# A change to a kernel

A Trainium2 kernel in raw Bass. Each change is traced through the code before it is run; then its result is given, and at the end why.

## The inputs

From the reference program:

~~~python
D_MODEL = 2048
BATCH = 1
SEQ = 256
DEPTH = 2
D_MIX = D_MODEL
RET_HEADS = 4
RET_DIM = D_MIX // 4
RET_HEAD_DIM = RET_DIM // RET_HEADS
RET_CHUNK = 128
ROPE_BASE = 10000.0
HG_HEADS = 4
HG_DIM = D_MIX // 4
HG_HEAD_DIM = HG_DIM // HG_HEADS
HG_CHUNK = 64
M_DIM = D_MIX - RET_DIM - HG_DIM
M_HEAD_DIM = 64
M_HEADS = M_DIM // M_HEAD_DIM
M_GROUPS = 2
M_STATE = 128
M_CONV = 4
M_CHUNK = 128
M_CONV_DIM = M_DIM + 2 * M_GROUPS * M_STATE
D_FF = 4 * D_MODEL
DEEPNORM_ALPHA = (2 * DEPTH) ** 0.25
DEEPNORM_BETA = (8 * DEPTH) ** -0.25
LN_EPS = 1e-5
RMS_EPS = 1e-6
N_ADA = 6
IN_SPLITS = (RET_DIM, RET_DIM, RET_DIM, RET_DIM,
             HG_DIM, HG_DIM, HG_DIM, HG_DIM,
             M_DIM, M_CONV_DIM, M_HEADS)
IN_COLS = 4 * RET_DIM + 4 * HG_DIM + M_DIM + M_CONV_DIM + M_HEADS
kernel_name = "hymba_style_ret_hgrn2_ssd_deepnorm_adaln"
_drawn_inputs = setup_inputs
def setup_inputs(seed: int = 0) -> dict:
    key = jax.random.key(seed)
    ks = jax.random.split(key, 20)
    f32 = jnp.float32
    nrm = lambda k, shp, s: jax.random.normal(k, shp, f32) * s
    dt0 = jnp.exp(jax.random.uniform(ks[12], (DEPTH, M_HEADS), f32, math.log(1e-3), math.log(1e-1)))
    return {
        "x": nrm(ks[0], (BATCH, SEQ, D_MODEL), 1.0),
        "c": nrm(ks[1], (BATCH, D_MODEL), 1.0),
        "positions": jnp.tile(jnp.arange(SEQ, dtype=jnp.int32)[None], (BATCH, 1)),
        "lb_logits": nrm(ks[2], (DEPTH, HG_DIM), 0.1),
        "w_in": nrm(ks[3], (DEPTH, D_MODEL, IN_COLS), D_MODEL ** -0.5),
        "w_out": nrm(ks[4], (DEPTH, D_MIX, D_MODEL), D_MIX ** -0.5 * DEEPNORM_BETA),
        "w_ada": nrm(ks[5], (DEPTH, D_MODEL, N_ADA * D_MODEL), 0.3 * D_MODEL ** -0.5),
        "b_ada": nrm(ks[6], (DEPTH, N_ADA * D_MODEL), 0.02),
        "ln_g": 1.0 + nrm(ks[7], (DEPTH, 2, D_MODEL), 0.02),
        "ln_b": nrm(ks[8], (DEPTH, 2, D_MODEL), 0.02),
        "hg_norm_w": 1.0 + nrm(ks[9], (DEPTH, HG_DIM), 0.02),
        "m_conv_w": nrm(ks[10], (DEPTH, M_CONV, M_CONV_DIM), M_CONV ** -0.5),
        "m_conv_b": nrm(ks[11], (DEPTH, M_CONV_DIM), 0.02),
        "m_dt_bias": dt0 + jnp.log(-jnp.expm1(-dt0)),
        "m_a_log": jnp.log(jax.random.uniform(ks[13], (DEPTH, M_HEADS), f32, 1.0, 16.0)),
        "m_d": 1.0 + nrm(ks[14], (DEPTH, M_HEADS), 0.02),
        "m_norm_w": 1.0 + nrm(ks[15], (DEPTH, M_DIM), 0.02),
        "w1": nrm(ks[16], (DEPTH, D_MODEL, D_FF), D_MODEL ** -0.5),
        "w2": nrm(ks[17], (DEPTH, D_FF, D_MODEL), D_FF ** -0.5 * DEEPNORM_BETA),
    }
def setup_inputs(seed=0):
    import zlib
    import numpy as np
    out = dict(_drawn_inputs(seed))
    spreads = {}
    factors = {'lb_logits': 5.962, 'hg_norm_w': 8.0, 'm_conv_b': 5.687, 'm_d': 8.0, 'm_norm_w': 7.327}
    for name, (base, spread) in spreads.items():
        noise = np.random.default_rng([zlib.crc32(name.encode()), seed]).standard_normal(out[name].shape)
        drawn = base * np.exp(spread * noise) if base else spread * noise
        out[name] = __import__('jax').numpy.asarray(drawn.astype(out[name].dtype))
    for name, factor in factors.items():
        out[name] = (out[name] * factor).astype(out[name].dtype)
    return out
~~~

## The kernel

This version passes the check below. Parts that the changes do not touch are left out, as marked.

~~~python
import math
from contextlib import ExitStack
import numpy as np
import concourse.bass as bass
from concourse import mybir
ALU = mybir.AluOpType
ACT = mybir.ActivationFunctionType
AX = mybir.AxisListType
F32 = mybir.dt.float32
F32R = mybir.dt.float32r
BF16 = mybir.dt.bfloat16
I32 = mybir.dt.int32
ds = bass.ds
P = 128
D = 2048
SEQ = 256
DEPTH = 2
KT = D // P
DFF = 4 * D
IN_COLS = 6672
UW = 1024
RAW_SLOTS, W_SLOTS, ADR_SLOTS = 9, 6, 3
# ... lines 23 to 30 stand in the diff
ADA_LAG = 5
NPASS = 25
NUNIT = NPASS * KT
FF0 = 9
TAIL, LAST_TAIL = 4, 6
H_AT = {0: 0, 1: 1, 2: 2, 4: 3, 6: 4, 8: 5, 10: 6, 12: 7}
RES_AT = {4: (0, 0), 5: (0, 1), 7: (1, 0), 8: (1, 1), 10: (2, 0), 11: (2, 1), 14: (3, 0), 15: (3, 1)}
BY_POOL = [[], []]
GROUPS = 4
ALPHA = (2 * DEPTH) ** 0.25
# ... lines 41 to 47 stand in the diff
ADA_AT = [{}, {}]
ADA_DUE = [{due: q for q, _, due in plan} for plan in ADA_PLAN]
for plan, at_ in zip(ADA_PLAN, ADA_AT):
    for q_, n0, due in plan:
# ... lines 52 to 60 left out
K_ID, K_TRI, K_DG = 0, 128, 128 + 384
# ... lines 62 to 90 left out
def hybrid_trunk(nc, x, c, positions, lb_logits, w_in, w_out, w_ada, b_ada, ln_g, ln_b, hg_norm_w,
                 m_conv_w, m_conv_b, m_dt_bias, m_a_log, m_d, m_norm_w, w1, w2, consts, out):
    with ExitStack() as ctx:
        place = {"at": (nc.sbuf_base + 63) // 64 * 64}
        def sb(name, shape, dt=F32, at=None):
            size = int(np.prod(shape[1:])) * (2 if dt == BF16 else 4)
            if at is None:
                at = place["at"]
                place["at"] += (size + 31) // 32 * 32
            t = nc.alloc_sbuf_tensor_at(name, shape, dt, offset=at)
            return t
        base = place["at"]
        X = sb("X", [P, 2, D])
# ... lines 104 to 115 left out
        ACC = sb("ACC", [P, UW])
        K = sb("K", [P, K_KEEP])
# ... lines 118 to 123 left out
        CT = sb("CT", [P, KT])
# ... lines 125 to 129 left out
        SC = sb("SC", [P, 2, KT])
        SH = sb("SH", [P, 2, KT])
# ... lines 132 to 149 left out
        DTC = sb("DTC", [P, 2, 2, 16])
# ... lines 151 to 158 left out
        def W(name, kb, shape, dt=F32):
            return sb(name, shape, dt, at=w_at + kb * KB)
# ... lines 161 to 201 left out
        TM[3] = TM[2]
        HJ = W("HJ", 0, [P, P])
        LNG = W("LNG", 8, [P, D])
        GB = W("GB", 16, [P, D])
# ... lines 206 to 212 stand in the diff
        LMs = sb("LMs", [P, 1024], at=t2l_at + 12 * KB)
        FREQ = W("FREQ", 12, [P, 64])
        POSI = sb("POSI", [P, 2], I32, at=w_at + 13 * KB)
        POSF = W("POSF", 14, [P, 2])
# ... lines 217 to 223 left out
        PS = ctx.enter_context(nc.psum_tensor("PS", [P, 8, 512], F32))
        PB = [PS[:, i, :] for i in range(8)]
        class Signal:
            def __init__(self, name, per=0, first=0):
                self.sem = ctx.enter_context(nc.semaphore(name))
                self.per, self.first = per, first
            def at(self, layer, count):
                return self.first + layer * self.per + count
# ... lines 232 to 240 left out
        ada_sum = Signal("ada_sum", 12, 4)
        ada_cols = Signal("ada_cols", 12, 4)
# ... lines 243 to 250 left out
        hT_tx = Signal("hT_tx", 32)
# ... lines 252 to 329 left out
        pro_T = Signal("pro_T")
        pro_pt = Signal("pro_pt")
        pro_act = Signal("pro_act")
        pro_c = Signal("pro_c")
        pro_cT = Signal("pro_cT")
# ... lines 335 to 340 stand in the diff
        order = {e: Signal(f"{e}_order") for e in ("act", "dve", "pool")}
        class Order:
            def __init__(self, eng, sig):
                self.eng, self.sig, self.n = eng, sig, 0
# ... lines 345 to 358 left out
        ones = K[:, K_TRI + P:K_TRI + P + 1]
# ... lines 360 to 368 left out
        turned = [q for q, _, due in sorted(ADA_PLAN[0], key=lambda x: x[2]) if q % 12 // 2 not in (2, 5)
                  and due not in (50, 92)]
        def width(p):
            return 528 if p == 3 else UW
        def bank(p, b):
            return PB[4 * (p % 2) + b]
        def work(p, b):
            return PB[4 * (1 - p % 2) + b]
# ... lines 377 to 383 left out
            return ff_sum.at(layer, 8 * g - 4 + 2 * (a + 1))
        def is_gate(q):
            return q % 12 // 2 in (2, 5)
        def cols_at(layer, q):
# ... lines 388 to 394 stand in the diff
        def ada_arrived(a):
            return ada_in[adr_slot(a)].sem, 16 * ((a - 64) // ADR_SLOTS + 1)
        def ada_added(a):
            return 2 + len(BY_VECTOR) + a - 64 + 1
        def pro_slot(a):
            if a >= PRO_ROUNDS * PRO_SLOTS:
                i = (a - PRO_ROUNDS * PRO_SLOTS) % (PRO_SLOTS - RAW_SLOTS)
                rounds = PRO_ROUNDS + (a - PRO_ROUNDS * PRO_SLOTS) // (PRO_SLOTS - RAW_SLOTS) + 1
                return RAW2[:, i, :], raw2_in[i].sem, 16 * rounds
            i, rounds = a % PRO_SLOTS, a // PRO_SLOTS + 1
            if i < RAW_SLOTS:
# ... lines 406 to 420 stand in the diff
            before = sum(u <= n for u in BY_POOL[layer])
            if by_pool(layer, n):
                return lo_pool.sem, lo_pool.at(layer, before)
            return lo_done.sem, lo_done.at(layer, n + 1 - before)
# ... lines 425 to 430 left out
        def unit_width(n):
            return width(n // KT) if n < FF0 * KT else UW
        def bc(ap, shape):
            return ap.broadcast_to(shape)
        block = ctx.enter_context(nc.Block())
        @block.sync
        def _(sp):
            def ada_load(a):
                q, k = divmod(a, 16)
                if a >= 64 + ADR_SLOTS:
                    sp.wait_ge(ada_mac.sem, ada_added(a - ADR_SLOTS))
                row, col = ADA_SEQ[q] // 12 * D + k * P, ADA_SEQ[q] % 12 * UW
                sp.dma_start(ADR[:, adr_slot(a), :], w_ada_r[row:row + P, col:col + UW]
                             ).then_inc(ada_in[adr_slot(a)].sem, 16)
            def raw_load(layer, n, src):
                slot = raw_slot(layer, n)
                if layer == 0 and n < RAW_SLOTS:
                    sp.wait_ge(*pro_used((PRO_ROUNDS - 1) * PRO_SLOTS + n))
# ... lines 449 to 455 left out
            for a in range(64):
                if a >= PRO_SLOTS:
                    sp.wait_ge(*pro_used(pro_before(a)))
                dst, arrived, _ = pro_slot(a)
# ... lines 460 to 465 left out
                sp.dma_start(dst, src).then_inc(arrived, 16)
                for n in UNITS_AFTER.get(a, ()):
                    raw_load(0, n, w_in_r[n * P:(n + 1) * P, COL0[0]:COL0[0] + UW])
            for layer in range(DEPTH):
                for p in range(FF0):
                    for kt in range(KT):
# ... lines 472 to 476 left out
                        else:
                            src = w_out_r[ds(layer * D + OUT_ORDER[kt] * P, P), (p - 7) * UW:(p - 6) * UW]
# ... lines 479 to 481 left out
                for g in range(GROUPS):
                    for m in range(4 * KT):
                        s, kt = divmod(m, KT)
# ... lines 485 to 488 left out
                        elif s < 2:
                            src = w1_r[ds(layer * D + kt * P, P), ds(g * D + s * UW, UW)]
                        else:
                            src = w2_r[ds(layer * DFF + g * D + kt * P, P), (s - 2) * UW:(s - 1) * UW]
# ... lines 493 to 495 left out
            for i in range(8):
                r, ch = divmod(i, 4)
                sp.wait_ge(x_out.sem, i + 1)
                cols = slice(ch * 512, (ch + 1) * 512)
                sp.dma_start(out_r[:, r, cols], X[:, r, cols]).then_inc(out_done.sem, 16)
            sp.wait_ge(out_done.sem, 16 * 8)
        @block.gpsimd
        def _(pool):
            link = Order(pool, order["pool"])
            pool.memset(EPS[:, :], LN_EPS)
# ... lines 506 to 511 stand in the diff
            pool.memset(NMR[:, :], 0.0).then_inc(x_ready.sem, 6)
            pool.wait_ge(hi_done.sem, hi_done.at(0, 16))
            for dst, src in ((LMs[:, :], consts[:, K_LM:K_LM + 1024]), (MLR[:, :], consts[:, K_ML:K_LM]),
                             (K[:, K_DG:], consts[:, K_DG:K_KEEP])):
                pool.dma_start(dst, src).then_inc(pro_k.sem, 16)
            def add_y(layer, k, half):
                for b in range(4):
                    r, col = b // 2, half * UW + (b % 2) * 512
                    pool.wait_ge(gated.sem, gated.at(layer, k + b + 1))
                    xc = X[:, r, col:col + 512]
                    pool.tensor_tensor(xc, xc, Y4[:, b, :], ALU.add).then_inc(x_add.sem, 1)
# ... lines 523 to 527 left out
            def load_gate_bias(layer, s, half):
                pool.dma_start(GB[:, half * UW:(half + 1) * UW],
                               b_ada[ds(layer, 1), (2 + 3 * s) * D + half * UW:(2 + 3 * s) * D + (half + 1) * UW
                                     ].squeeze(0).partition_broadcast(P)).then_inc(gb_in[half].sem, 16)
            for layer in range(DEPTH):
                for p in range(FF0):
                    for kt in range(KT):
                        at, n = (p, kt), p * KT + kt
                        if p in (2, 3) and kt in HG_X1:
                            i = (p - 2) * 4 + HG_X1.index(kt)
                            h, t = divmod(i, 2)
# ... lines 539 to 542 left out
                            pool.tensor_tensor(E2[:, i % 2, 0:7, :], E2[:, i % 2, 0:7, :],
                                               bc(kk.unsqueeze(1), [P, 7, P]), ALU.mult).then_inc(hg_ek.sem, 1)
# ... lines 545 to 580 left out
        def _(act):
            link = Order(act, order["act"])
# ... lines 583 to 604 left out
            act.activation(E16[:, :], PB[0][:, 0:KT], ACT.Exp, scale=-1.0).then_inc(pro_act.sem, 1)
            for dst, src in loads:
                act.dma_start(dst, src, allow_slow_non_contiguous=True).then_inc(pro_in.sem, 16)
            act.wait_ge(pro_T.sem, 1)
# ... lines 609 to 614 stand in the diff
            act.activation(SIN[:, :, :], ANG[:, :, :], ACT.Sin).then_inc(pro_act.sem, 1)
            act.activation(S2[:, :, :], ANG[:, :, :], ACT.Sin, scale=0.5).then_inc(pro_act.sem, 1)
            def hi_split(layer, n):
                w, k = unit_width(n), raw_slot(layer, n)
                act.wait_ge(raw_in[k].sem, raw_landed(layer, n))
                act.wait_ge(unit_done.sem, unit_done.at(layer, n + 1) - W_SLOTS)
                act.activation(WH[:, wh_slot(layer, n), 0:w], RAW[:, k, 0:w], ACT.Copy).then_inc(hi_done.sem, 1)
            def t_out(tt_, src, k, dst, hi_sig, scale, bias):
                for j in range(2):
                    s = scale[:, j:j + 1] if scale is not None else 1.0
                    b = bias[:, j:j + 1] if bias is not None else 0.0
                    cols = src[:, j * SEQ:(j + 1) * SEQ]
                    act.activation(tt_[:, (k + j) % 4, :], cols, ACT.Identity, bias=b, scale=s)
                    act.activation(dst[:, j, :], cols, ACT.Identity, bias=b, scale=s).then_inc(hi_sig.sem, 1)
            def h_tiles(layer, s, b):
                if layer == 0 and s == 0 and b in (0, 4):
                    act.wait_ge(pro_cols.sem, 1 + b // 4)
                elif b == (6 if layer == 0 and s == 0 else 0):
                    act.wait_ge(cols_set.sem, cols_set.at(layer, s + 1))
                if b == 0:
                    act.wait_ge(xT_first.sem, xT_first.at(layer, s + 1))
                for j in range(2):
                    if b or j:
                        act.wait_ge(xT.sem, xT.at(layer, 8 * s + b + 1))
                    kt = 2 * b + j
                    cols = x_bank(layer, s, kt)[:, j * SEQ:(j + 1) * SEQ]
                    bias, scale = SH[:, s, kt:kt + 1], SC[:, s, kt:kt + 1]
                    act.activation(HTh[:, kt, :], cols, ACT.Identity, bias=bias, scale=scale).then_inc(hT_hi.sem, 1)
                    if kt >= 4:
                        act.wait_ge(hT_ready.sem, hT_ready.at(layer, 16 * s + kt - 3))
                    act.activation(TX[:, kt % 4, :], cols, ACT.Identity, bias=bias, scale=scale
                                   ).then_inc(hT_tx.sem, 1)
# ... lines 647 to 654 left out
            def rsqrt(layer, k, cols):
                act.wait_ge(rs_in.sem, rs_in.at(layer, k))
                act.activation(RA[:, 0:cols], RV[:, 0:cols], ACT.Sqrt).then_inc(rs_act.sem, 1)
            def ln_sqrt(count, r0, r1):
                act.wait_ge(rs_in.sem, count)
                act.activation(RA[:, r0:r1], MV[:, r0:r1, 1], ACT.Sqrt, bias=EPS[:, 0:1]).then_inc(rs_act.sem, 1)
            def scale_ln(layer, s):
                act.wait_ge(ln_gb_in.sem, ln_gb_in.at(layer, 32 * (s + 1)))
                act.activation(LNG[:, :], LNG[:, :], ACT.Copy, scale=ALPHA)
                act.activation(LNB[:, :], LNB[:, :], ACT.Copy, scale=ALPHA).then_inc(ln_scaled.sem, 1)
# ... lines 665 to 680 left out
            def evacuate(layer, p):
                act.wait_ge(unit_done.sem, unit_done.at(layer, KT * (p + 1)))
                halves = [(r, h) for r in range(2) for h in range(2)]
                if p == 0:
                    act.activation(QT[:, 0:2, :], bank(0, 0)[:, :], ACT.Copy)
                    act.activation(QT[:, 2:4, :], bank(0, 1)[:, :], ACT.Copy)
                    act.activation(EQ[:, 0:4, :], bank(0, 2)[:, :], ACT.Sigmoid)
                    ins = act.activation(EQ[:, 4:8, :], bank(0, 3)[:, :], ACT.Sigmoid)
                elif p in (1, 5):
                    val, gate = (V, SG) if p == 1 else (RVv, RSG)
                    for r in range(2):
                        act.activation(val[:, r, :], bank(p, 2 * r)[:, :], ACT.Copy)
                    for r in range(2):
                        ins = act.activation(gate[:, r, :], bank(p, 2 * r + 1)[:, :], ACT.Silu)
                elif p == 2:
                    for b in range(4):
                        ins = act.activation(U[:, 2 * b:2 * b + 2, :], bank(2, b)[:, :], ACT.Copy)
                elif p == 3:
                    act.activation(BU[:, 0:2, :], bank(3, 0)[:, :], ACT.Copy)
                    act.activation(BU[:, 2:4, :], bank(3, 1)[:, :], ACT.Copy)
                    ins = act.activation(DTR[:, :], bank(3, 2)[0:16, 0:SEQ], ACT.Copy)
                elif p == 4:
                    act.wait_ge(t2_ready.sem, t2_ready.at(layer, 4))
                    for r, h in halves:
                        ins = act.activation(QK[:, r, h * 512:(h + 1) * 512], bank(4, 2 * r + h)[:, :], ACT.Copy)
# ... lines 706 to 709 left out
            def conv_tap3(layer, p, src, dst, first, count):
                act.wait_ge(set_free.sem, set_free.at(layer, p + 1))
                for j in range(count):
                    t = first + j
                    act.activation(dst[:, j, :], src[:, j, :], ACT.Identity, bias=cCB[:, t:t + 1],
                                   scale=cCW[:, 3, t:t + 1]).then_inc(cv_in.sem, 1)
            def hg_out(layer, i, p):
                h, t = divmod(i, 2)
                act.wait_ge(hg_o.sem, hg_o.at(layer, i + 1))
                o = work(p, 2)[:, 0:P]
# ... lines 720 to 732 stand in the diff
                    for kt in range(KT):
                        n = p * KT + kt
                        if (W_SLOTS if layer else PRO_SPLITS) <= n + AHEAD < FF0 * KT + 2:
                            hi_split(layer, n + AHEAD)
                        at = (p, kt)
                        if layer and p == 0 and kt % 2 == 0 and kt < 14:
                            h_tiles(layer, 0, kt // 2 + 1)
                        if layer == 0 and at == (0, 10):
                            h_tiles(0, 0, 7)
                        if at == (1, 3) and layer == 0:
                            for r in range(2):
                                act.activation(X[:, r, :], X[:, r, :], ACT.Copy, scale=ALPHA)
# ... lines 745 to 751 left out
                        if at == (1, 9):
                            act.wait_ge(hg_logT.sem, hg_logT.at(layer, 1))
                            act.activation(LFh[:, 0, :], work(1, 0)[:, :], ACT.Copy)
                            act.activation(LFh[:, 1, :], work(1, 1)[:, :], ACT.Copy).then_inc(hg_log.sem, 1)
                        if p in (2, 3) and kt in HG_X1:
                            i = (p - 2) * 4 + HG_X1.index(kt)
# ... lines 758 to 764 left out
                        if (p, kt - 1) in HG_O:
                            hg_out(layer, HG_O.index((p, kt - 1)), p)
                        if p in (2, 3) and kt in HG_M and HG_M.index(kt) % 2:
# ... lines 768 to 771 left out
                            act.activation(SX[:, :], work(p, 0)[:, 0:P], ACT.Copy).then_inc(hg_sx.sem, 1)
# ... lines 773 to 800 left out
                        if at == (4, 12):
                            act.wait_ge(dt_cum.sem, dt_cum.at(layer, 1))
                            act.activation(CUMh[:, :], CUM[:, :], ACT.Copy).then_inc(cum_hi.sem, 1)
                            act.wait_ge(dt_rows.sem, dt_rows.at(layer, 1))
                            act.activation(DTC[:, :, :, :], work(4, 2)[:, 0:64], ACT.Copy).then_inc(dt_ready.sem, 1)
                        if p == 5 and kt in M_ARG:
# ... lines 807 to 812 left out
                            for e in range(2):
                                hd = 2 * i + e
                                cb = work(5, 2 + i % 2)[:, e * SEQ:(e + 1) * SEQ]
                                act.activation(MW[:, i % 2, e, 0:SEQ], cb, ACT.Relu, scale=-1.0,
                                               bias=DTC[:, 0, 1, hd:hd + 1])
                                ins = act.activation(MW[:, i % 2, e, SEQ:384], cb[:, P:SEQ], ACT.Relu, scale=-1.0,
                                                     bias=DTC[:, 1, 1, hd:hd + 1])
# ... lines 820 to 823 left out
                        if at == (6, 4):
# ... lines 825 to 828 left out
                            act.activation(RKT[:, 2:4, :], work(6, 3)[:, :], ACT.Copy).then_inc(r_Te.sem, 1)
# ... lines 830 to 849 left out
                for g in range(GROUPS):
                    def take_out(k, after, src):
# ... lines 852 to 857 left out
                        act.activation(FS[:, k % 2, :], src, ACT.Copy).then_inc(ff_out.sem, 1)
                    def square_high(k):
                        act.wait_ge(ff_sq.sem, ff_sq.at(layer, g * 8 + k + 1))
                        act.activation(T2h[:, 2 * k:2 * k + 2, :], SQ[:, k % 2, :], ACT.Copy).then_inc(ff_hi.sem, 1)
# ... lines 862 to 882 left out
        def _(dve):
            link = Order(dve, order["dve"])
            tt, ts, stt = dve.tensor_tensor, dve.tensor_scalar, dve.scalar_tensor_tensor
            def ada_mul(a):
# ... lines 887 to 889 left out
                if k == 0:
                    dve.wait_ge(ada_sum.sem, q)
# ... lines 892 to 896 left out
            def ada_out(sum_count, col, bank_ap):
                dve.wait_ge(ada_sum.sem, sum_count)
                tt(ADA[:, ds(col, 8)], bank_ap[:, 0:8], PT[:, ds(col, 8)], ALU.add).then_inc(ada_cols.sem, 1)
            def gate_out(q, p):
                layer, s, half = q // 12, q % 12 // 6, q % 2
                dve.wait_ge(ada_sum.sem, ADA_POS[q] + 1)
# ... lines 903 to 906 left out
                ins.then_inc(ada_cols.sem, 1)
            def conditioning_out(q, p, b):
                if is_gate(q):
                    gate_out(q, p)
                elif q in turned:
                    dve.wait_ge(ada_sum.sem, ADA_POS[q] + 1)
                    at = 4 * (1 - p % 2) + 2
                    dve.tensor_reduce(TOTAL[:, :], PS[:, at:at + 2, :].rearrange("p b (i k) -> p (b i) k", k=P), AX.X,
                                      ALU.add).then_inc(ada_total.sem, 1)
                    dve.wait_ge(ada_total.sem, turned.index(q) + 1)
                    tt(ADA[:, ds(q * 8, 8)], TOTAL[:, :], PT[:, ds(q * 8, 8)], ALU.add).then_inc(ada_cols.sem, 1)
# ... lines 918 to 929 left out
            def tables():
# ... lines 931 to 935 left out
                dve.wait_ge(pro_pt.sem, 1)
# ... lines 937 to 944 left out
                ts(ANG[:, :, :], ANG[:, :, :], 3.1415925, -3.1415925, ALU.min, ALU.max).then_inc(pro_dve.sem, 1)
# ... lines 946 to 967 left out
            def h_lo(layer, s, b):
                for kt in (2 * b, 2 * b + 1):
                    t_lo(TX, hT_tx, hT_tx.at(layer, 16 * s + kt + 1), kt, HTh[:, kt, :], HTl[:, kt, :], hT_ready)
# ... lines 971 to 974 left out
            def newton(count, var, eps, rr, ra):
                dve.wait_ge(rs_act.sem, count)
# ... lines 977 to 980 left out
            def rms(layer, k, cols, width_):
                ts(RV[:, 0:cols], SSQ[:, 0:cols], 1.0 / width_, RMS_EPS, ALU.mult, ALU.add).then_inc(rs_in.sem, 1)
                newton(rs_act.at(layer, k), RV[:, 0:cols], 0.0, RR[:, 0:cols], RA[:, 0:cols]).then_inc(rs_out.sem, 1)
# ... lines 984 to 988 left out
            def quarter(layer, s, i, p, k, passes):
# ... lines 990 to 998 left out
                tt(xc, xc, Y4[:, i, :], ALU.add).then_inc(x_add.sem, 1)
# ... lines 1000 to 1006 left out
            def norm(r, c0, c1):
                xc = X[:, r, c0:c1]
                ts(xc, xc, MV[:, r, 0:1], RR[:, r:r + 1], ALU.subtract, ALU.mult).then_inc(x_ready.sem, 1)
# ... lines 1010 to 1014 left out
            def layer_norm(layer, s, p, k, passes, gate, n):
                dve.wait_ge(ada_cols.sem, cols_at(layer, gate))
# ... lines 1017 to 1030 left out
            def last_layer_norm(layer, p, k, passes, gate):
# ... lines 1032 to 1037 left out
                def rest(ch):
                    xc, cols = X[:, 0, ch * 512:(ch + 1) * 512], slice(ch * 512, (ch + 1) * 512)
                    stt(xc, xc, RR[:, 0:1], LNB[:, cols], ALU.mult, ALU.add).then_inc(ln_mul.sem, 1)
                def finish(ch):
                    xc, cols = X[:, 0, ch * 512:(ch + 1) * 512], slice(ch * 512, (ch + 1) * 512)
                    dve.wait_ge(ln_mul.sem, ch + 1)
                    stt(xc, LNG[:, cols], NMR[:, 0:1], xc, ALU.mult, ALU.add).then_inc(x_out.sem, 1)
                def finish_low(ch):
                    xc = X[:, 1, ch * 512:(ch + 1) * 512]
                    dve.wait_ge(ln_w.sem, ch + 1)
                    stt(xc, xc, RR[:, 1:2], work(p, ch)[:, :], ALU.mult, ALU.add).then_inc(x_out.sem, 1)
                dve.wait_ge(ada_cols.sem, cols_at(layer, gate))
# ... lines 1050 to 1067 left out
                ts(DIAG[:, :], ident, NMR[:, 1:2], None, ALU.mult).then_inc(ln_diag.sem, 1)
# ... lines 1069 to 1077 left out
            def residual(layer, s, ch, part):
                cols = slice(ch * 512, (ch + 1) * 512)
# ... lines 1080 to 1088 left out
            def gate_y(layer, p, k, half, passes, gate):
                dve.wait_ge(unit_done.sem, passes)
                dve.wait_ge(ada_cols.sem, cols_at(layer, gate))
# ... lines 1092 to 1101 left out
            def square_sum(layer, g, k):
# ... lines 1103 to 1105 left out
                tt(y, y, PS[:, b0:b0 + 2, 0:SEQ], ALU.add).then_inc(ff_sum.sem, 1)
# ... lines 1107 to 1112 left out
            def sub_layer_cols(layer, s):
                a0, li = layer * 96 + 48 * s, 2 * layer + s - 1
                dve.wait_ge(ada_cols.sem, cols_at(layer, 3 + 6 * s))
                sc, sh, shift = SC[:, s, :], SH[:, s, :], ADA[:, ds(a0, 16)]
                link(ts(sc, ADA[:, ds(a0 + 16, 16)], 1.0, None, ALU.add))
                link(tt(sh, sc, PT[:, T_LNB + 16 * li:T_LNB + 16 * li + 16], ALU.mult))
                tt(sh, sh, shift, ALU.add)
                tt(sc, sc, PT[:, T_LNG + 16 * li:T_LNG + 16 * li + 16], ALU.mult).then_inc(cols_set.sem, 1)
            def conv(layer, src, dst, j, t, last):
                dve.wait_ge(cv_in.sem, cv_in.at(layer, t + 1))
                for tap in (2, 1, 0):
                    sh = 3 - tap
                    ins = stt(dst[:, j, sh:SEQ], src[:, j, 0:SEQ - sh], cCW[:, tap, t:t + 1], dst[:, j, sh:SEQ],
                              ALU.mult, ALU.add)
                    if tap:
                        link(ins)
                if last:
                    ins.then_inc(cv_done.sem, 1)
            def hg_mask(layer, i, p):
# ... lines 1132 to 1139 left out
                link(tt(MS[:, 0:4, :], MS[:, 0:4, :], MS[:, 4:8, :], ALU.add))
                link(tt(MS[:, 0:2, :], MS[:, 0:2, :], MS[:, 2:4, :], ALU.add))
                tt(SM[:, :], MS[:, 0, :], MS[:, 1, :], ALU.add).then_inc(hg_sm.sem, 1)
            def first_mul(a):
# ... lines 1144 to 1153 stand in the diff
                ins.then_inc(ada_mac.sem, 1)
            def first_muls(blocks):
                for a in blocks:
                    if a in BY_VECTOR:
# ... lines 1158 to 1170 stand in the diff
                dve.tensor_copy(SH[:, 0, t0:t1], ADA[:, t0:t1]).then_inc((cols_set if g == 3 else pro_cols).sem, 1)
# ... lines 1172 to 1213 stand in the diff
            lo_split(0, 13)
            h_lo(0, 0, 6)
            for layer in range(DEPTH):
                for p in range(FF0):
                    for kt in range(KT):
                        n = p * KT + kt
                        at = (p, kt)
                        if p in (2, 3) and kt in HG_M:
                            hg_mask(layer, (p - 2) * 4 + HG_M.index(kt), p)
                        if (layer or n + AHEAD >= PRO_SPLITS) and n + AHEAD < FF0 * KT + 2:
                            lo_split(layer, n + AHEAD)
                        if layer and p == 0 and kt % 2 == 0 and kt < 14:
                            h_lo(layer, 0, kt // 2 + 1)
                        if layer == 0 and at == (0, 10):
                            h_lo(0, 0, 7)
# ... lines 1229 to 1238 left out
                        if at == (1, 3):
                            dve.wait_ge(set_free.sem, set_free.at(layer, 1))
                            for h in range(4):
                                fh = EQ[:, 2 * h:2 * h + 2, :]
                                ts(fh, fh, cOML[:, h:h + 1], cLB[:, h:h + 1], ALU.mult, ALU.add
                                   ).then_inc(hg_f.sem, 1)
                            dve.wait_ge(hg_f.sem, hg_f.at(layer, 4))
                            ts(KTt[:, :, :], EQ[:, :, :], -1.0, 1.0, ALU.mult, ALU.add).then_inc(hg_k.sem, 1)
# ... lines 1247 to 1271 left out
                        if at == (4, 5):
                            dve.wait_ge(dt_exp.sem, dt_exp.at(layer, 1))
                            ts(DTW[2][:, :], DTW[1][:, :], 1.0, None, ALU.add).then_inc(dt_u.sem, 1)
# ... lines 1275 to 1283 left out
                        if at == (4, 7):
# ... lines 1285 to 1291 left out
                            dve.tensor_tensor_scan(CUM[:, :], bc(ones[0:16, :], [16, SEQ]), DTW[0][:, :], 0.0,
                                                   ALU.mult, ALU.add).then_inc(dt_cum.sem, 1)
# ... lines 1294 to 1316 left out
                        if at in ((5, 3), (5, 11)):
# ... lines 1318 to 1320 left out
                            a1 = RA1[:, :].rearrange("p (h f) -> p h f", f=64)
# ... lines 1322 to 1325 left out
                            tt(b1, qk, bc(SIN[:, r, :].unsqueeze(1), [P, 16, 64]), ALU.mult).then_inc(r_prod.sem, 1)
                        if at in ((5, 4), (5, 14)):
# ... lines 1328 to 1333 left out
                            tt(qh[:, :, 1, :], bh[:, :, 0, :], ah[:, :, 1, :], ALU.add).then_inc(r_rot.sem, 1)
                        if p == 5 and kt in M_MUL:
# ... lines 1336 to 1339 left out
                            tt(MW[:, i % 2, :, :], MW[:, i % 2, :, :],
                               bc(SB[:, i // 4, :].unsqueeze(1), [P, 2, 384]), ALU.mult).then_inc(m_m.sem, 1)
# ... lines 1342 to 1356 left out
                        if at == (6, 9):
# ... lines 1358 to 1360 left out
                            for i in range(8):
                                cols = slice((i % 4) * P, (i % 4 + 1) * P)
# ... lines 1363 to 1429 left out
        def _(pe):
            mm, tr = pe.matmul, pe.transpose
            def ada_sums(mac_count, bank_ap):
                pe.wait_ge(ada_mac.sem, mac_count)
                for i in range(8):
                    ins = mm(bank_ap[:, i:i + 1], ACC[:, i * P:(i + 1) * P], ones, start=True, stop=True)
                ins.then_inc(ada_sum.sem, 1)
            def gate_sums(mac_count, p):
                pe.wait_ge(ada_mac.sem, mac_count)
                for h in range(2):
                    ins = mm(work(p, 2 + h)[:, :], ones_all, ACC[:, h * 512:(h + 1) * 512], start=True, stop=True)
                ins.then_inc(ada_sum.sem, 1)
            def conditioning_sums(q, p, b):
                if is_gate(q):
                    gate_sums(ada_added(16 * ADA_POS[q] + 15), p)
                elif q in turned:
                    pe.wait_ge(ada_mac.sem, ada_added(16 * ADA_POS[q] + 15))
                    for i in range(8):
                        ins = tr(work(p, 2 + i // 4)[:, i % 4 * P:(i % 4 + 1) * P], ACC[:, i * P:(i + 1) * P], ident)
                    ins.then_inc(ada_sum.sem, 1)
# ... lines 1450 to 1452 left out
            tr(PB[0][:, 0:KT], CS[:, :], ident[0:KT, 0:KT]).then_inc(pro_cT.sem, 1)
            pe.wait_ge(pro_st.sem, 16 * 10)
            for j, rows in enumerate((P, P, 104, 96)):
                at = min(j * P, T_LNG)
                ins = tr(PB[1][:, at:at + rows], ST[0:rows, j, :], ident[0:rows, 0:rows])
# ... lines 1458 to 1465 stand in the diff
                for j in range(2):
                    for r in range(2):
                        kt = 2 * b + j
                        ins = tr(x_bank(layer, s, kt)[:, j * SEQ + r * P:j * SEQ + (r + 1) * P],
                                 X[:, r, kt * P:(kt + 1) * P], ident)
                    if b == 0 and j == 0:
                        ins.then_inc(xT_first.sem, 1)
                ins.then_inc(xT.sem, 1)
            def first_unit(layer, s, n, p, kt, first, last):
                pe.wait_ge(*lo_ready(layer, n))
                slot = (wh_slot(layer, n), raw_slot(layer, n))
                for i, (a, w) in enumerate(((HTh, WH), (HTh, WL), (HTl, WH))):
# ... lines 1478 to 1481 left out
                    for j in range(8):
                        dst = bank(p, j // 2)[:, (j % 2) * SEQ:(j % 2 + 1) * SEQ]
                        ins = mm(dst, w[:, slot[w is WL], j * P:(j + 1) * P], a[:, kt, :],
                                 start=first and i == 0 and j % 2 == 0, stop=last and i == 2, skip_group_check=True)
                ins.then_inc(unit_done.sem, 1)
            def last_units(layer, s, units, p, tiles):
                for q in range(4):
                    r, h = divmod(q, 2)
                    rows = slice(r * P, (r + 1) * P)
                    for n, kt in zip(units, tiles):
# ... lines 1492 to 1494 left out
                        for i, (a, w) in enumerate(((T2h, WH), (T2h, WL), (T2l, WH))):
                            ins = mm(bank(p, q)[:, :], a[:, kt, rows], w[:, slot[w is WL], h * 512:(h + 1) * 512],
# ... lines 1497 to 1501 left out
            def unit(layer, n, m, p, kt, left, kind, first, last):
# ... lines 1503 to 1512 left out
                else:
                    tiles = 4 if kind == "bc" else 8
                    for j in range(tiles):
                        dst = bank(p, j // 2)[:, (j % 2) * SEQ:(j % 2 + 1) * SEQ]
                        cols = slice(j * P, (j + 1) * P)
# ... lines 1518 to 1525 left out
            def split_columns(layer, n, p, i):
                pe.wait_ge(*lo_ready(layer, n))
                wh, wl = wh_slot(layer, n), raw_slot(layer, n)
                for t in range(2):
                    kt = 2 * i + t
                    for j in range(4):
                        cols = slice(t * 512 + j * P, t * 512 + (j + 1) * P)
                        mm(bank(p, j)[:, :], WH[:, wh, cols], HT[:, kt, :, :], start=kt == 0, stop=False,
                           skip_group_check=True)
# ... lines 1535 to 1537 left out
            def hg_levels(layer, i, p):
# ... lines 1539 to 1548 left out
                for lo, hi, m in ((0, 384, 512), (384, 512, (7 + t) * P)):
                    for part, f in enumerate((LFh, LFl)):
                        f = f[:, t, h * P:(h + 1) * P]
                        ins = mm(work(p, 1)[:, lo:hi], f, MLR[:, m:m + hi - lo], start=part == 0, stop=part == 1)
                ins.then_inc(hg_x.sem, 1)
            def hg_scores(layer, i, p):
                h, t = divmod(i, 2)
                rows = slice(t * P, (t + 1) * P)
# ... lines 1557 to 1559 left out
                for lv in range(7):
                    mm(work(p, 2 + lv // 4)[:, (lv % 4) * P:(lv % 4 + 1) * P], E2[:, i % 2, lv, :], EQ2[:, i % 2, lv, :],
                       start=True, stop=True)
                if t == 1:
                    if i in HG_EARLY:
                        pe.wait_ge(hg_e.sem, hg_e.at(layer, i + 2))
                    mm(work(p, 0)[:, 0:P], CROSSK[:, :], EQ2[:, i % 2, 7, :], start=True, stop=True)
                mm(work(p, 3)[:, 384:512], KTt[:, h, rows], QT[:, h, rows], start=True, stop=True
                   ).then_inc(hg_s.sem, 1)
            def hg_output(layer, i, p):
                h, t = divmod(i, 2)
                cols = slice(h * P, (h + 1) * P)
                pe.wait_ge(hg_sm.sem, hg_sm.at(layer, i + 1))
                o = work(p, 2)[:, 0:P]
                ins = mm(o, SM[:, :], V[:, t, cols], start=True, stop=(t == 0))
                if t == 1:
                    pe.wait_ge(hg_sx.sem, hg_sx.at(layer, (i + 1) // 2))
                    ins = mm(o, SX[:, :], V[:, 0, cols], start=False, stop=True)
                ins.then_inc(hg_o.sem, 1)
            def rows_to_t2(src, bank_of, n):
                for j in range(n):
                    for r in range(2):
# ... lines 1582 to 1643 stand in the diff
                    kind = "bc" if p == 3 else "cols" if p in (0, 2) else "rows"
                    if p == 1:
                        pe.wait_ge(hT_tx.sem, hT_tx.at(layer, 16))
                    if p >= 2:
# ... lines 1648 to 1663 left out
                    for kt in range(KT):
                        n = p * KT + kt
                        at = (p, kt)
                        if n - 3 in ADA_DUE[layer]:
                            pe.wait_ge(ada_cols.sem, ADA_POS[ADA_DUE[layer][n - 3]] + 1)
                        if layer == 0 and n < PRO_UNITS:
                            continue
                        if layer and p == 0 and kt in H_AT:
                            x_transpose(layer, 0, H_AT[kt])
# ... lines 1673 to 1810 left out
                for g in range(GROUPS):
                    for m in range(4 * KT):
                        s, kt = divmod(m, KT)
                        p = ff_pass(g, m)
                        if m == 0:
                            if g == 0:
                                pe.wait_ge(ada_cols.sem, cols_at(layer, 5))
# ... lines 1818 to 1820 left out
                        if m == 16 and g == 0:
                            pe.wait_ge(gated.sem, gated.at(layer, 8))
                            pe.wait_ge(hT_tx.sem, hT_tx.at(layer, 32))
# ... lines 1824 to 1854 left out
                        if n - 3 in ADA_DUE[layer]:
                            pe.wait_ge(ada_cols.sem, ADA_POS[ADA_DUE[layer][n - 3]] + 1)
# ... lines 1857 to 1880 left out
~~~

## The check

Each version is built for the chip and then run in the instruction-level simulator with its race detector on. The run must end, and the outputs must be finite and agree with the reference within bounds. A version can fail by a data race, a semaphore race, a deadlock, NaN or inf, wrong values, a read of memory that it has not written, or a refusal by the build. The simulator fills memory that was never written with NaN and refuses most reads of bytes that still belong to an earlier tile.

## Change 1, to the kernel above

~~~diff
--- before.py
+++ after.py
@@ -23,8 +23,8 @@
 PRO_SLOTS = 16
 PRO_ROUNDS = 3
 PRO_UNITS, PRO_SPLITS = 11, 14
-BY_TENSOR = [a for a in range(64) if (a < 48 and a % 16 in (3, 6, 9, 12, 15)) or a in (51, 55, 59, 63)]
-BY_VECTOR = [a for a in range(64) if a not in BY_TENSOR]
+BATCHES = [(0, 4), (6, 10), (16, 20), (22, 26), (32, 36), (38, 42), (48, 52), (53, 57), (58, 62)]
+BY_VECTOR = [a for a in range(64) if not any(a0 <= a < a1 for a0, a1 in BATCHES)]
 UNITS_AFTER = {39: (0,), 41: (1,), 43: (2,), 45: (3,), 49: (4,), 51: (5,), 53: (6,), 55: (7,), 57: (8,), 59: (9,),
                61: (10,), 63: (11,)}
 AHEAD = 4
@@ -41,7 +41,7 @@
 LN_EPS, RMS_EPS = 1e-5, 1e-6
 ADA_SEQ = [0, 1, 2, 3, 6, 7, 8, 9, 4, 5, 10, 11, 12, 13, 14, 15, 18, 19, 20, 21, 16, 17, 22, 23]
 ADA_POS = {q: s for s, q in enumerate(ADA_SEQ)}
-ADA_PLAN = [[(6, 12, 28), (7, 29, 50), (8, 75, 92), (9, 93, 106), (4, 107, 125), (5, 126, 140),
+ADA_PLAN = [[(6, 7, 20), (7, 21, 34), (8, 35, 50), (9, 75, 92), (4, 93, 106), (5, 107, 134),
              (10, 144, 172), (11, 173, 195), (12, 196, 220), (13, 221, 248), (14, 249, 266),
              (15, 267, 292), (18, 293, 315), (19, 316, 340), (20, 341, 364), (21, 365, 392)],
             [(16, 80, 106), (17, 107, 134), (22, 144, 172), (23, 173, 195)]]
@@ -206,7 +206,9 @@
         LNB = W("LNB", 24, [P, D])
         Y4 = W("Y4", 0, [P, 4, 512])
         FS, SQ = Y4[:, 0:2, :], Y4[:, 2:4, :]
-        PACC = [ACC, W("ACC2", 24, [P, UW])]
+        PACC = [ACC, W("ACC3", 28, [P, UW])]
+        ROWS = W("ROWS", 24, [P, UW])
+        FOUR = sb("FOUR", [P, 1])
         RAW2 = sb("RAW2", [P, PRO_SLOTS - RAW_SLOTS, UW], at=t2h_at)
         ST = W("ST", 0, [P, 4, P])
         CS = W("CS", 3, [KT, P])
@@ -335,6 +337,7 @@
         pro_k = Signal("pro_k")
         pro_lm = Signal("pro_lm")
         pro_pe = Signal("pro_pe")
+        pro_rows = Signal("pro_rows")
         pro_cols = Signal("pro_cols")
         pro_dve = Signal("pro_dve")
         out_done = Signal("out_done")
@@ -388,7 +391,7 @@
             return ADA_POS[12 * layer + q] + 1
         def x_bank(layer, s, kt):
             if layer == 0 and s == 0:
-                return work(0, kt // 2 % 3)
+                return work(0, kt // 2 % 2)
             return work(s * FF0, 3 if kt == 1 else kt // 2 % 4)
         def adr_slot(a):
             return (a - 64) % ADR_SLOTS
@@ -406,15 +409,16 @@
                 return RAW[:, i, :], raw_in[i].sem, 16 * rounds
             return RAW2[:, i - RAW_SLOTS, :], raw2_in[i - RAW_SLOTS].sem, 16 * rounds
         def pro_used(a):
-            if a in BY_TENSOR:
-                return pro_pe.sem, BY_TENSOR.index(a) + 1
+            for i, (a0, a1) in enumerate(BATCHES):
+                if a0 <= a < a1:
+                    return pro_pe.sem, i + 1
             return ada_mac.sem, 2 + BY_VECTOR.index(a) + 1
         def pro_before(a):
             if a >= PRO_ROUNDS * PRO_SLOTS:
                 return a - (PRO_SLOTS - RAW_SLOTS)
             return a - PRO_SLOTS
-        def pro_bank(g):
-            return (PB[3], PB[2], PB[7], PB[7])[g]
+        def pro_bank(g, h):
+            return PB[(2, 0, 6, 6)[g] + h]
         def by_pool(layer, n):
             return n in BY_POOL[layer]
         def lo_ready(layer, n):
@@ -506,6 +510,9 @@
             pool.memset(RV[:, :], 1.0)
             pool.memset(RR[:, :], 1.0).then_inc(unit_done.sem, W_SLOTS)
             pool.memset(IDLE[:, :], 0.0)
+            link(pool.memset(FOUR[:, :], 0.0))
+            for j in range(4):
+                link(pool.memset(FOUR[32 * j:32 * j + 1, :], 1.0))
             pool.memset(SSQ[:, :], 1.0).then_inc(ada_mac.sem, 2)
             pool.dma_start(X[:, :, :], x_r).then_inc(pro_x.sem, 16)
             pool.wait_ge(pro_x.sem, 16)
@@ -609,6 +616,14 @@
             act.activation(PT[:, :], PB[1][:, 0:456], ACT.Copy).then_inc(pro_pt.sem, 1)
             act.wait_ge(pro_in.sem, 16 * 6)
             act.activation(AL[:, :], AL[:, :], ACT.Exp).then_inc(pro_act.sem, 1)
+            def first_rows(g):
+                act.wait_ge(pro_pe.sem, sum(a0 < 16 * g + 16 for a0, _ in BATCHES))
+                if g:
+                    act.wait_ge(ada_sum.sem, g)
+                for h in range(2):
+                    ins = act.activation(ROWS[:, h * 512:(h + 1) * 512], pro_bank(g, h)[:, :], ACT.Copy)
+                ins.then_inc(pro_rows.sem, 1)
+            first_rows(0)
             act.wait_ge(pro_dve.sem, 1)
             act.activation(LX[:, :], LX[:, :], ACT.Exp).then_inc(pro_act.sem, 1)
             act.wait_ge(pro_dve.sem, 2)
@@ -720,13 +735,20 @@
                 act.activation(LF[:, t, h * P:(h + 1) * P], o, ACT.Copy)
                 act.activation(HJ[:, :], o, ACT.Square, accum_out=SSQ[:, t * 4 + h:t * 4 + h + 1]
                                ).then_inc(hg_oe.sem, 1)
+            first_rows(1)
             act.activation(ACT_IDLE[:, :], PT[:, 0:1], ACT.Identity)
-            for b in range(4):
+            for b in range(3):
                 h_tiles(0, 0, b)
-            for n in range(PRO_SPLITS):
+            hi_split(0, 0)
+            h_tiles(0, 0, 3)
+            hi_split(0, 1)
+            first_rows(2)
+            for n in range(2, PRO_SPLITS):
                 hi_split(0, n)
-                if n in (6, 7):
-                    h_tiles(0, 0, n - 2)
+                if n in (5, 7):
+                    h_tiles(0, 0, (n + 3) // 2)
+                if n == 10:
+                    first_rows(3)
             h_tiles(0, 0, 6)
             for layer in range(DEPTH):
                 for p in range(FF0):
@@ -1144,10 +1166,10 @@
                 block_, arrived, count = pro_slot(a)
                 acc, k = PACC[a // 16 % 2], a % 16
                 dve.wait_ge(arrived, count)
-                if k == 0:
+                if k == 4:
                     if a >= 32:
                         dve.wait_ge(ada_sum.sem, a // 16 - 1)
-                    ins = ts(acc[:, :], block_, CT[:, 0:1], None, ALU.mult)
+                    ins = ts(acc[:, :], block_, CT[:, k:k + 1], None, ALU.mult)
                 else:
                     dve.wait_ge(ada_mac.sem, 2 + BY_VECTOR.index(a))
                     ins = stt(acc[:, :], block_, CT[:, k:k + 1], acc[:, :], ALU.mult, ALU.add)
@@ -1158,13 +1180,13 @@
                         first_mul(a)
             def first_out(g):
                 if g < 2:
-                    ada_out(g + 1, 16 * g, pro_bank(g))
+                    ada_out(g + 1, 16 * g, pro_bank(g, 0))
                     return
                 dve.wait_ge(ada_sum.sem, g + 1)
                 c0 = 8 + 4 * (g - 2)
                 both = slice(c0, c0 + 32)
                 out, bias = (x[:, both].rearrange("p (t n) -> p t n", t=2)[:, :, 0:4] for x in (ADA, PT))
-                tt(out, pro_bank(g)[:, 0:8].rearrange("p (t n) -> p t n", t=2), bias, ALU.add).then_inc(ada_cols.sem, 1)
+                tt(out, pro_bank(g, 0)[:, 0:8].rearrange("p (t n) -> p t n", t=2), bias, ALU.add).then_inc(ada_cols.sem, 1)
             def first_cols(g, t0, t1):
                 dve.wait_ge(ada_cols.sem, g + 1)
                 ts(SC[:, 0, t0:t1], ADA[:, 16 + t0:16 + t1], 1.0, None, ALU.add)
@@ -1172,42 +1194,39 @@
             first_muls(range(0, 16))
             dve.wait_ge(pro_pt.sem, 1)
             tables()
-            first_muls(range(16, 24))
+            first_muls(range(16, 22))
             first_out(0)
             tables_end()
             layer_cols(0)
-            first_muls(range(24, 36))
+            first_muls(range(22, 32))
             first_out(1)
             first_cols(1, 0, 8)
-            first_muls(range(36, 39))
             h_lo(0, 0, 0)
-            first_muls(range(39, 40))
+            first_muls(range(32, 38))
             h_lo(0, 0, 1)
-            first_muls(range(40, 42))
+            h_lo(0, 0, 2)
             lo_split(0, 0)
-            h_lo(0, 0, 2)
-            first_muls(range(42, 43))
+            first_muls(range(38, 43))
+            h_lo(0, 0, 3)
             lo_split(0, 1)
-            h_lo(0, 0, 3)
-            first_muls(range(43, 45))
+            first_muls(range(43, 44))
             lo_split(0, 2)
-            first_muls(range(45, 46))
+            first_muls(range(44, 46))
             lo_split(0, 3)
-            first_muls(range(46, 50))
+            first_muls(range(46, 48))
             lo_split(0, 4)
             first_out(2)
             first_cols(2, 8, 12)
-            first_muls(range(50, 52))
+            first_muls(range(48, 53))
             lo_split(0, 5)
-            first_muls(range(52, 54))
             lo_split(0, 6)
             h_lo(0, 0, 4)
-            first_muls(range(54, 56))
             lo_split(0, 7)
+            first_muls(range(53, 58))
             h_lo(0, 0, 5)
             for n in range(8, 12):
-                first_muls(range(40 + 2 * n, 42 + 2 * n))
                 lo_split(0, n)
+            first_muls(range(58, 64))
             lo_split(0, 12)
             first_out(3)
             first_cols(3, 12, 16)
@@ -1458,8 +1477,8 @@
             ins.then_inc(pro_T.sem, 1)
             def x_transpose(layer, s, b):
                 if layer == 0 and s == 0:
-                    if b >= 3:
-                        pe.wait_ge(hT_tx.sem, hT_tx.at(0, 2 * (b - 3) + 2))
+                    if b >= 2:
+                        pe.wait_ge(hT_tx.sem, hT_tx.at(0, 2 * (b - 2) + 2))
                 elif b >= 3:
                     pe.wait_ge(hT_tx.sem, hT_tx.at(layer, 16 * s + 2 * max(b - 4, 0) + 2))
                 pe.wait_ge(x_ready.sem, x_ready.at(layer, 6 * s + (2 if b == 0 else 4 if b < 4 else 6)) - 6)
@@ -1582,62 +1601,63 @@
                         ins = tr(bank_of(j // 2)[:, (j % 2) * SEQ + r * P:(j % 2) * SEQ + (r + 1) * P],
                                  src[:, r, j * P:(j + 1) * P], ident)
                 ins.then_inc(t2_T.sem, 1)
-            def first_block(a):
-                g, k = divmod(a, 16)
-                block_, arrived, count = pro_slot(a)
-                pe.wait_ge(arrived, count)
-                for i in range(8):
-                    ins = mm(pro_bank(g)[:, i:i + 1], block_[:, i * P:(i + 1) * P], CT[:, k:k + 1],
-                             start=a % 16 == 3 and i == 0, stop=False, skip_group_check=True)
+            def first_batch(i):
+                a0, a1 = BATCHES[i]
+                g = a0 // 16
+                for a in range(a0, a1):
+                    pe.wait_ge(*pro_slot(a)[1:])
+                for h in range(2):
+                    for j, a in enumerate(range(a0, a1)):
+                        ins = mm(pro_bank(g, h)[32 * j:32 * j + 32, :], bc(CT[:, a % 16:a % 16 + 1], [P, 32]),
+                                 pro_slot(a)[0][:, h * 512:(h + 1) * 512], start=a % 16 < 4,
+                                 stop=i + 1 == len(BATCHES) or BATCHES[i + 1][0] // 16 > g)
                 ins.then_inc(pro_pe.sem, 1)
             def first_sums(g):
-                pe.wait_ge(*pro_used(BY_VECTOR[-1] if g == 3 else 16 * g + 14))
+                pe.wait_ge(pro_rows.sem, g + 1)
+                pe.wait_ge(*pro_used(16 * g + 15))
                 for i in range(8):
-                    ins = mm(pro_bank(g)[:, i:i + 1], PACC[g % 2][:, i * P:(i + 1) * P], ones, start=False,
-                             stop=True, skip_group_check=True)
+                    cols = slice(i * P, (i + 1) * P)
+                    mm(pro_bank(g, 0)[:, i:i + 1], ROWS[:, cols], FOUR[:, :], start=True, stop=False)
+                    ins = mm(pro_bank(g, 0)[:, i:i + 1], PACC[g % 2][:, cols], ones, start=False, stop=True)
                 ins.then_inc(ada_sum.sem, 1)
             def early_unit(n):
                 first_unit(0, 0, n, 0, n, n == 0, False)
             pe.wait_ge(pro_in.sem, 16 * 6)
             pe.wait_ge(*pro_used(BY_VECTOR[0]))
-            for a in (3, 6, 9):
-                first_block(a)
-            for b in range(3):
+            first_batch(0)
+            first_batch(1)
+            for b in range(2):
                 x_transpose(0, 0, b)
-            first_block(12)
-            first_block(15)
             first_sums(0)
-            for a in (19, 22, 25, 28, 31):
-                first_block(a)
+            pe.wait_ge(pro_pt.sem, 1)
+            first_batch(2)
+            first_batch(3)
             first_sums(1)
-            first_block(35)
-            first_block(38)
+            first_batch(4)
             pe.wait_ge(ada_cols.sem, 2)
+            x_transpose(0, 0, 2)
             x_transpose(0, 0, 3)
+            first_batch(5)
             early_unit(0)
-            first_block(41)
+            early_unit(1)
             x_transpose(0, 0, 4)
-            early_unit(1)
-            first_block(44)
+            early_unit(2)
             x_transpose(0, 0, 5)
-            early_unit(2)
-            x_transpose(0, 0, 6)
             early_unit(3)
-            first_block(47)
             first_sums(2)
             early_unit(4)
             pe.wait_ge(ada_cols.sem, 3)
-            first_block(51)
+            first_batch(6)
             early_unit(5)
             early_unit(6)
-            first_block(55)
+            x_transpose(0, 0, 6)
+            first_batch(7)
             early_unit(7)
+            early_unit(8)
             x_transpose(0, 0, 7)
-            early_unit(8)
-            first_block(59)
             early_unit(9)
+            first_batch(8)
             early_unit(10)
-            first_block(63)
             first_sums(3)
             for layer in range(DEPTH):
                 for p in range(FF0):
~~~

### Trace

1. Hunks in order.
 - BY_TENSOR becomes nine four-block BATCHES; BY_VECTOR is the rest.
 - ADA_PLAN: q6 due 20, q7 34, q8 50, q9 92, q4 106, q5 134.
 - ACC3 at W+28 KB, ROWS at W+24 KB, FOUR [P,1]; new semaphore pro_rows.
 - x_bank rotates over two banks; pro_used counts batches; pro_bank(g, h) gives PB2/3, PB0/1, PB6/7, PB6/7.
 - Pool fills FOUR; ACT gains first_rows; its h_tiles/hi_split order moves.
 - DVE starts each sum at k == 4; first_out reads bank h=0; DVE order moves.
 - PE: x_transpose waits from b >= 2; first_batch, new first_sums, new order.

2. Operands of `first_batch`. Output `[32*j:32*j+32, :]` starts at partition 0/32/64/96, 512 fp32, one bank. lhsT is CT's column broadcast to 32, rhs is [P,512] fp32, both SBUF. The skill's PSUM page makes the zero region bank × quadrant, so four starts in one bank touch four quadrants. Starts: blocks 0–3, 16–19, 32–35, 48–51 have a%16 < 4; 6, 22, 38, 53 (5), 58 (10) do not. Each quadrant starts once per group. Stop falls on batches 1, 3, 5, 8, the last of each group.

3. Arithmetic. Each quadrant holds its row sum 32 times; FOUR has 1 at 0, 32, 64, 96, so ROWS.T @ FOUR counts each once. Blocks 4,5,10–15 (20,21,26–31; 36,37,42–47; 52,57,62,63) go to DVE. The first is k=4 in every group, so `if k == 4` initialises with CT[:, 4:5]. Nothing is lost or doubled. In first_sums each column's start/stop pair closes before the next start clears the bank's bits, so that clear costs nothing.

4. FOUR visible to PE? The memsets are linked, then SSQ raises ada_mac by 2, and PE waits ada_mac >= 3 through `pro_used(BY_VECTOR[0])`. Ordered.

5. PSUM reuse. PB1 held PT's source; `pe.wait_ge(pro_pt.sem, 1)` precedes batch 2. PB0's CT source was consumed before block 4's multiply. PB0–3 under early_unit(0): PE waits ada_cols 2, after first_out(0) and (1), and those follow first_rows through pro_rows. PB6/7 for group 3: batch 6 follows ada_cols 3. Overwriting bank(g,0) in sums waits pro_rows g+1. x banks are PB4/PB5: b=2 waits hT_tx 2, b=7 waits 12, which is tile set b=5 done. No overlap with PB6.

6. ROWS and PACC reuse. first_rows(g) waits ada_sum g. Block 36 waits ada_sum 1, block 52 waits 2. Both match the last reader. Its pro_pe thresholds are 2, 4, 6, 9, the batches per group.

7. Deadlock at the start? Sums(0) needs pro_rows 1; ACT issues first_rows(0) after AL, needing batches 0 and 1, blocks 0–9 without slot waits. Sums(1) needs first_rows(1), which needs batch 3 (22–25, slots freed by batch 1) and ada_sum 1. DVE reaches block 31 before first_out(1). Progress.

8. Middle. Unit 0 loads after block 39 and waits batch 4; PE issues batch 4 before any unit. h_tiles(2) needs hT_ready 2 from h_lo(0); hi_split(0) then feeds lo_split(0). Batch 5 (38–41) needs batches 3; unit 1 waits batch 4. first_rows(2) needs pro_pe 6, and batch 5 comes before early_unit(0). lo_split(2) then gets hi_split(2). Sums(2) needs units 0–3, h_lo 0–1, block 47; DVE has done block 47 before first_out(2). h_tiles(4) follows pro_cols 2 from first_cols(2).

9. End. Blocks 55, 56 wait batch 6, issued after ada_cols 3. Block 57's multiply stands after lo_split(7), whose unit 7 follows block 55: loadable. Batch 7 comes before early_unit(7). Blocks 60, 61 wait batch 7. first_rows(3) stands after hi_split(10) and needs batch 8, which needs early_unit(9), lo_split(9), x_transpose 7 (hT_tx 12): all produced earlier. hi_split(10) needs unit 4 done. Sums(3) needs block 63 after lo_split(11); hi_split(11) is after first_rows(3), which does not need it. No cycle.

10. q6's 16 products over n=7..19. If ADA_LAG places loads 5 units after the product's unit, a=64 loads at SP unit 12; a=67 at about 14 waits product 64 at DVE unit 7, which needs splits 12 and 13, already loaded. A lag in the other direction would have blocked the passing plan too: a=67 would sit at SP 10, before unit 12. The building lines are left out. ACC: the first product waits ada_sum 4. Closed for the printed part.

11. Does q6 at (1,4) write PB2/3 before ACT has evacuated pass 0? DVE's last products stand around unit 18 or 19, behind lo_split(22 or 23), which need ACT hi_splits issued after the evacuation if that stands at the start of pass 1; the call is left out. ACT is FIFO, and (1,3) waits set_free too. Probably ordered. q7 at (2,2) uses PB6/7 turned; the HG_X1 and score positions in pass 2 are left out, so a meeting with hg_scores in those banks cannot be excluded or shown.

12. q8 at 50 and q9 at 92 are now the unturned pair, as `due not in (50, 92)` selects; ada_out handles any q. q4 at 106 and q5 at 134 copy layer 1's dues 106 and 134. ADA_SEQ order still equals plan order, so counts hold.

13. ACC3 at W+28..32 and ROWS at 24..28: LNB spans that range, so space exists; other prologue tenants there are left out. FOUR costs 32 bytes.

14. Weighing: no fault is established. The riskiest new access is the overwrite of the batch bank by first_sums, closed by `pe.wait_ge(pro_rows.sem, g + 1)`; what remains is the q7 transpose at (2,2) and the W+28 KB tenant, both behind unprinted lines. The forecast is a pass.

Verdict before the run: it passes the check (chance of passing: 73 in 100).

### Result

The version passed the check. It also gave the right result on a Trainium2 chip.

## Why change 1 passed

A near version failed with a data race:

~~~text
PsumBankConflict: PSUM bank conflict (core 0): PE WRITE(PS) and the earlier Activation READ(PS) both use PSUM bank 1, partitions 0-31, and nothing orders them: the earlier instruction is Activation instruction #20 and engine PE is only synchronized with Activation instructions through #13.
Prior Instruction I-2785 : ACT Activation wait:S[pro_T]>=1 out=[dt.float32@PT_64_set:[[456, 128], [1, 456]]] in=[dt.float32@PS_set+512:[[4096, 128], [1, 456]], 0, 1, 0] func=ActivationFunctionType.Copy  update:S[pro_pt]++1
[cut]
~~~

From that version to this one:

~~~diff
--- before.py
+++ after.py
@@ -419,5 +419,5 @@
             return a - PRO_SLOTS
         def pro_bank(g, h):
-            return PB[(0, 2, 6, 6)[g] + h]
+            return PB[(2, 0, 6, 6)[g] + h]
         def by_pool(layer, n):
             return n in BY_POOL[layer]
@@ -1630,4 +1630,5 @@
                 x_transpose(0, 0, b)
             first_sums(0)
+            pe.wait_ge(pro_pt.sem, 1)
             first_batch(2)
             first_batch(3)
~~~

The easiest place to break was the reuse of a transpose bank for batch sums. ACT copies the table out of bank 1 with `act.activation(PT[:, :], PB[1][:, 0:456], ACT.Copy).then_inc(pro_pt.sem, 1)`.

In the near version `pro_bank` began `(0, 2, 6, 6)`, so `first_batch(0)`, h = 1, wrote PB1. The message names that pair: a PE write and Activation instruction #20, the read whose update is `S[pro_pt]++1`, while PE was synchronized only through #13. The first batch writes into PB1 had no wait on that copy.

Two lines differ. With `(2, 0, 6, 6)`, group 0 uses PB2 and PB3, so the reported write of PB1 by batch 0 is gone, and PB1 is first overwritten by batch 2. Before that batch stands `pe.wait_ge(pro_pt.sem, 1)`, the increment raised by the copy itself. `first_sums(0)`, which stands earlier still, also waits for `pro_rows`, raised by an Activation instruction after the copy, so the added wait makes explicit an order that the printed code already seems to give.

The deciding rule comes from the message and from the skill's PSUM page: two engines on one bank and 32-partition quadrant must be ordered, whatever the columns. Moving the groups without the wait, or adding the wait without moving them, is not run.

The overwrites of the batch banks by `first_sums` are held against ACT's reads by `pe.wait_ge(pro_rows.sem, g + 1)`. The version passed the check and was right on the chip.

The trace in hindsight. The forecast was right. Step 5 treats the bank and the read of the near version's message: "PB1 held PT's source", with the `pro_pt` wait ahead of batch 2. The write in the message is batch 0's, and step 5 did not say that group 0's place in PB2 and PB3 is what keeps that batch off PB1. The slot waits, batch thresholds 2, 4, 6, 9 and the two-bank x rotation recount correctly. Steps 10, 11 and 13 rested on left-out lines: the placement by `ADA_LAG`, the evacuation call and the pass-2 bank use, and other prologue tenants. The result settles those doubts for this version, though not by naming the lines that close them.

To carry over. When PSUM work is moved to other banks, find for each bank the last read by another engine before its first new write, and check that the writing engine waits, directly or through another engine's waits, on a semaphore raised by that read or by a later compute instruction of the same in-order engine.
